# A change to a kernel

A Trainium2 kernel in Tile. Each change is traced through the code before it is run; then its result is given, and at the end why.

## The inputs

From the reference program:

~~~python
D_MODEL = 1024
BATCH = 1
SEQ = 512
DEPTH = 2
GRID_W = 64
CTX_LEN = 256
HEAD_DIM = 64
MIX_WIDTH = D_MODEL
N_GROUPS = 4
GROUP_WIDTH = MIX_WIDTH // N_GROUPS
DIFF_HEADS = GROUP_WIDTH // HEAD_DIM
DIFF_QK_DIM = HEAD_DIM // 2
SWA_HEADS = GROUP_WIDTH // HEAD_DIM
SWA_KV_HEADS = 2
SWA_GROUP = SWA_HEADS // SWA_KV_HEADS
SWA_WINDOW = 128
SWA_BLOCK = 128
NA_HEADS = GROUP_WIDTH // HEAD_DIM
NA_ROWS_MAX = 8
NA_COLS = 16
SCONV_CH = GROUP_WIDTH
SCONV_WIDTH = 3
D_FF = 2816
FFN_CONV_WIDTH = 3
Q_BLOCK = 128
ROPE_THETA = 10000.0
EPS = 1e-6
NEG_INF = -1e30
A_Q = DIFF_HEADS * 2 * DIFF_QK_DIM
A_K = A_Q
A_V = DIFF_HEADS * HEAD_DIM
A_COLS = A_Q + A_K + A_V
B_Q = SWA_HEADS * HEAD_DIM
B_KV = SWA_KV_HEADS * HEAD_DIM
B_COLS = B_Q + 2 * B_KV
C_W = NA_HEADS * HEAD_DIM
C_COLS = 3 * C_W
D_COLS = 3 * SCONV_CH
IN_COLS = A_COLS + B_COLS + C_COLS + D_COLS
kernel_name = "hybrid_parallel_heads_diffusion_trunk"
_drawn_inputs = setup_inputs
def setup_inputs(seed: int = 0) -> dict:
    key = jax.random.key(seed)
    ks = jax.random.split(key, 24)
    f32 = jnp.float32
    nrm = lambda k, shape, s: jax.random.normal(k, shape, f32) * s
    return {
        "x": nrm(ks[0], (BATCH, SEQ, D_MODEL), 1.0),
        "c": nrm(ks[1], (BATCH, D_MODEL), 1.0),
        "ctx": nrm(ks[2], (BATCH, CTX_LEN, D_MODEL), 1.0),
        "c_ctx": nrm(ks[3], (D_MODEL,), 1.0),
        "norm_mix_w": 1.0 + nrm(ks[4], (DEPTH, D_MODEL), 0.01),
        "norm_ffn_w": 1.0 + nrm(ks[5], (DEPTH, D_MODEL), 0.01),
        "w_mod": nrm(ks[6], (DEPTH, D_MODEL, 6 * D_MODEL), 0.5 * D_MODEL ** -0.5),
        "b_mod": nrm(ks[7], (DEPTH, 6 * D_MODEL), 0.02),
        "w_in": nrm(ks[8], (DEPTH, D_MODEL, IN_COLS), D_MODEL ** -0.5),
        "w_out": nrm(ks[9], (DEPTH, MIX_WIDTH, D_MODEL), MIX_WIDTH ** -0.5),
        "diff_lambda_q1": nrm(ks[10], (DEPTH, DIFF_QK_DIM), 0.1),
        "diff_lambda_k1": nrm(ks[11], (DEPTH, DIFF_QK_DIM), 0.1),
        "diff_lambda_q2": nrm(ks[12], (DEPTH, DIFF_QK_DIM), 0.1),
        "diff_lambda_k2": nrm(ks[13], (DEPTH, DIFF_QK_DIM), 0.1),
        "diff_subln_w": 1.0 + nrm(ks[14], (DEPTH, HEAD_DIM), 0.01),
        "swa_sink": nrm(ks[15], (DEPTH, SWA_HEADS), 0.5),
        "na_rpb": nrm(ks[16], (DEPTH, NA_HEADS, 2 * NA_ROWS_MAX - 1, 2 * NA_COLS - 1), 0.02),
        "sconv_w": nrm(ks[17], (DEPTH, SCONV_WIDTH, SCONV_CH), SCONV_WIDTH ** -0.5),
        "ffn_w_up": nrm(ks[18], (DEPTH, D_MODEL, 2 * D_FF), D_MODEL ** -0.5),
        "ffn_conv_w": nrm(ks[19], (DEPTH, FFN_CONV_WIDTH, 2 * D_FF), FFN_CONV_WIDTH ** -0.5),
        "ffn_conv_b": nrm(ks[20], (DEPTH, 2 * D_FF), 0.02),
        "ffn_w_down": nrm(ks[21], (DEPTH, D_FF, D_MODEL), D_FF ** -0.5),
        "final_norm_w": 1.0 + nrm(ks[22], (D_MODEL,), 0.01),
    }
def setup_inputs(seed=0):
    import zlib
    import numpy as np
    out = dict(_drawn_inputs(seed))
    spreads = {}
    factors = {'norm_mix_w': 8.0,
     'norm_ffn_w': 64.0,
     'diff_lambda_q1': 27.044,
     'diff_lambda_k1': 32.45,
     'diff_lambda_q2': 51.648,
     'diff_lambda_k2': 40.168,
     'diff_subln_w': 64.0,
     'swa_sink': 8.0,
     'na_rpb': 64.0,
     'ffn_conv_b': 56.346,
     'final_norm_w': 31.727}
    for name, (base, spread) in spreads.items():
        noise = np.random.default_rng([zlib.crc32(name.encode()), seed]).standard_normal(out[name].shape)
        drawn = base * np.exp(spread * noise) if base else spread * noise
        out[name] = __import__('jax').numpy.asarray(drawn.astype(out[name].dtype))
    for name, factor in factors.items():
        out[name] = (out[name] * factor).astype(out[name].dtype)
    return out
~~~

## The kernel

This version passes the check below. Parts that the changes do not touch are left out, as marked.

~~~python
import math
from contextlib import ExitStack
import numpy as np
import concourse.bass as bass
import concourse.tile as tile
from concourse import mybir
F32 = mybir.dt.float32
F32R = mybir.dt.float32r
AF = mybir.ActivationFunctionType
ALU = mybir.AluOpType
AX = mybir.AxisListType
D = 1024
KT = 8
SEQ = 512
CTX = 256
T = SEQ + CTX
DEPTH = 2
DFF = 2816
NF = DFF // 128
EPS = 1e-6
NEG = -(2.0 ** 100)
BIG = 2.0 ** 64 * (1 - 2.0 ** -23)
FMAX64 = 2.0 ** 122 * (1 - 2.0 ** -18)
CHUNKS = [(0, 8), (8, 15), (15, 22)]
W0 = [0, 8, 24, 32]
CTYPE = [0, 1, 1, 2]
COFF = [16, 8, 0]
O_BMOD, O_NM, O_NF, O_CONV, O_SCONV, O_LAM, O_SUB, O_SINK = 0, 48, 56, 64, 240, 246, 374, 375
NPAR = 379
SEGS = [(0, SEQ), (SEQ, T)]
HALVES = [(0, SEQ // 2), (SEQ // 2, SEQ)]
def f32v(ap):
    return ap.bitcast(F32)
class Trunk:
    def __init__(self, tc, d, ctx):
        self.tc, self.nc, self.d, self.ctx = tc, tc.nc, d, ctx
        self.n = 0
    def pool(self, name, bufs, **kw):
        return self.tc.tile_pool(name=name, bufs=bufs, **kw)
    def build(self):
        nc, tc, d = self.nc, self.tc, self.d
        ctx = self.ctx
        self.const = ctx.enter_context(self.pool("const", 1))
        self.wp = ctx.enter_context(self.pool("wp", 1))
        self.s3 = ctx.enter_context(self.pool("s3", 16))
        self.os = ctx.enter_context(self.pool("os", 3))
        self.sm = ctx.enter_context(self.pool("sm", 1))
        self.ps = ctx.enter_context(self.pool("ps", 1, space=bass.MemoryType.PSUM))
        c = self.const
        self.silc = c.tile([128, KT, 32], F32, name="silc")
        self.par = [c.tile([128, NPAR], F32, name=f"par{l}") for l in range(DEPTH)]
        self.fin = c.tile([128, KT], F32, name="fin")
        self.mod = [c.tile([128, 48, 2], F32, name=f"mod{l}") for l in range(DEPTH)]
        self.amix = [c.tile([128, KT, 2], F32, name=f"amix{l}") for l in range(DEPTH)]
        self.affn = [c.tile([128, KT, 2], F32, name=f"affn{l}") for l in range(DEPTH)]
        self.ident = c.tile([128, 128], F32, name="ident")
        self.identr = c.tile([128, 128], F32R, name="identr")
        self.ones = c.tile([128, 32], F32, name="ones")
        self.ones64 = c.tile([128, 128], F32, name="ones64")
        self.maskb = c.tile([128, 384], F32R, name="maskb")
        self.maskc = c.tile([128, 3, 32], F32, name="maskc")
        self.epst = c.tile([128, 1], F32, name="epst")
        self.epst2 = c.tile([128, 1], F32, name="epst2")
        cc = self.sm.tile([128, KT, 2], F32, name="cc")
        nc.sync.dma_start(out=cc, in_=d["cc"])
        nc.vector.memset(self.silc, 0.0)
        nc.scalar.activation(out=self.silc[:, :, 0:2], in_=cc, func=AF.Silu)
        nc.vector.memset(self.ones, 1.0 / D)
        nc.vector.memset(self.epst, EPS)
        nc.vector.memset(self.epst2, EPS / 64)
        xd = tc.dram_tile([128, KT, T], F32, name="xspill")
        self.od = tc.dram_tile([128, KT, 2, T], F32, name="ospill")
        fes = ExitStack()
        self.ffn_pools(fes)
        nc.sync.dma_start(out=self.ident, in_=d["ident"])
        x = []
        for k in range(KT):
            x.append(self.xp.tile([128, T], F32, tag="x", name="x"))
            nc.sync.dma_start(out=x[k], in_=d["xT"][:, k])
        for l in range(DEPTH):
            nc.sync.dma_start(out=self.par[l], in_=d["par"][l])
        nc.scalar.copy(out=self.identr, in_=self.ident)
        for h in (0, 1, 4, 5, 2, 3, 6, 7):
            self.mod_half(0, h)
        nc.sync.dma_start(out=self.ones64, in_=d["ones64"])
        nc.sync.dma_start(out=self.maskc, in_=d["maskc"])
        nc.sync.dma_start(out=self.fin, in_=d["fin"])
        mb = self.wp.tile([128, 384], F32, tag="raw", bufs=3, name="mb")
        nc.sync.dma_start(out=mb, in_=d["maskb"])
        nc.scalar.copy(out=self.maskb, in_=mb)
        self.scale_vec(0, self.amix[0], O_NM, 8)
        self.slow = False
        y = self.new_y()
        for sg in SEGS:
            self.norm(x, y, sg, self.amix[0], self.mod[0][:, 0:8])
        self.slow = True
        for l in range(DEPTH):
            need = l < DEPTH - 1
            NT = T if need else SEQ
            fes.close()
# ... lines 101 to 107 left out
            self.ffn_pools(fes)
            segs = SEGS if need else HALVES
            self.scale_vec(l, self.affn[l], O_NF, 32)
            xsrc = d["xT"] if l == 0 else xd
            s = self.load_o(NT)
            x = [self.xp.tile([128, T], F32, tag="x", name="x") for _ in range(KT)]
            for m in range(KT):
                nc.sync.dma_start(out=x[m][:, :NT], in_=xsrc[:, m, :NT])
            y = None
            for sg in segs:
                self.w_out(l, s, x, sg)
                y = y or self.new_y()
                self.norm(x, y, sg, self.affn[l], self.mod[l][:, 24:32])
            todo = []
            if need:
                todo = [lambda j=j: self.mod_dve(0, j, 2) for j in range(40, 48)]
                todo += [lambda j=j: self.mod_dve(1, j, 2 if j < 16 else 1) for j in range(48)]
                self.cbc = self.cp.tile([128, 2, D], F32, name="cbc")
                nc.sync.dma_start(out=self.cbc, in_=d["cbc"])
                nc.scalar.activation(out=self.cbc, in_=self.cbc, func=AF.Silu)
            y2 = []
            def after(sg, l=l, need=need, x=x, y2=y2):
                if need:
                    if not y2:
                        self.scale_vec(l + 1, self.amix[l + 1], O_NM, 8)
                        y2.extend(self.new_y())
                    self.norm(x, y2, sg, self.amix[l + 1], self.mod[l + 1][:, 0:8])
                    if sg[1] <= SEQ:
                        for k in range(KT):
                            nc.sync.dma_start(out=xd[:, k, sg[0]:sg[1]], in_=x[k][:, sg[0]:sg[1]])
                else:
                    self.final(x, sg)
# ... lines 140 to 142 left out
    def new_y(self):
        return [tuple(self.s3.tile([128, T], F32R, tag="s3", name=n) for n in ("yh", "yl")) for _ in range(KT)]
    def mixing_pools(self, es):
        mk = lambda n, b: es.enter_context(self.pool(n, b, reuse_waits="tile"))
        self.hl = mk("hl", 4)
        self.hl2 = mk("hl2", 2)
        self.stk = mk("stk", 5)
        self.vp = mk("vp", 4)
        self.wt = mk("wt", 2)
        self.cb = mk("cb", 2)
        self.pp = mk("pp", 5)
    def ffn_pools(self, es):
        mk = lambda n, b: es.enter_context(self.pool(n, b, reuse_waits="tile"))
        self.xp = mk("xp", 8)
        self.g = mk("g", 8)
        self.cp = mk("cp", 1)
        self.u = mk("u", 6)
    def mod_half(self, l, h):
        nc = self.nc
        acc = self.ps.tile([128, 512], F32, tag="pj", bufs=2, name="macc")
        for kh in range(2):
            raw = self.wp.tile([128, 4, 256], F32, tag="raw", bufs=3, name="mraw")
            nc.sync.dma_start(out=raw, in_=self.d["wmod"][h, kh])
            for g in range(4):
                nc.tensor.matmul(acc[32 * g:32 * g + 32, 0:256], lhsT=self.silc[:, kh * 4 + g, :], rhs=raw[:, g, :],
                                 start=(kh == 0), stop=(kh == 1), tile_position=(0, 32 * g))
        ev = self.sm.tile([128, 256], F32, tag="mev", bufs=1, name="mev")
        nc.scalar.copy(out=ev[:, 0:256], in_=acc[:, 0:256])
        for s in range(2):
            nc.tensor.transpose(acc[:, 256 + s * 128:384 + s * 128], ev[:, s * 128:s * 128 + 128], self.ident)
        m = self.mod[l][:, 2 * h:2 * h + 2]
        nc.vector.tensor_reduce(
            out=m, in_=acc[:, 256:512].rearrange("p (s g r) -> p s r g", s=2, g=4)[:, :, 0:2, :], axis=AX.X, op=ALU.add)
        b = self.par[l][:, O_BMOD + 2 * h:O_BMOD + 2 * h + 2]
        for j in range(2):
            nc.vector.tensor_tensor(out=m[:, :, j], in0=m[:, :, j], in1=b, op=ALU.add)
    def mod_dve(self, l, j, kinds):
        nc = self.nc
        raw = self.cp.tile([128, D], F32, tag="mrow", bufs=2, name="mrow")
        nc.sync.dma_start(out=raw, in_=self.d["wmodt"][l, j])
        for i in range(kinds):
            junk = self.cp.tile([128, D], F32, name="junk")
            nc.vector.scalar_tensor_tensor(out=junk, in0=raw, scalar=1.0, in1=self.cbc[:, i], op0=ALU.mult,
                                           op1=ALU.mult, accum_out=self.mod[l][:, j, i:i + 1])
        b = self.par[l][:, O_BMOD + j:O_BMOD + j + 1]
        m = self.mod[l][:, j, 0:kinds]
        nc.vector.tensor_scalar(out=m, in0=m, scalar1=b, scalar2=None, op0=ALU.add)
    def scale_vec(self, l, a, o_w, m0):
        nc = self.nc
        for j in range(2 if l == 0 or m0 == 8 else 1):
            nc.vector.scalar_tensor_tensor(
                out=a[:, :, j], in0=self.mod[l][:, m0:m0 + 8, j], scalar=1.0,
                in1=self.par[l][:, o_w:o_w + 8], op0=ALU.add, op1=ALU.mult)
    def rstd_of(self, x, a, b):
# ... lines 197 to 200 left out
        for k in range(KT):
            sq = self.u.tile([128, T], F32, tag="u", name="sq")
# ... lines 203 to 208 left out
        ms = self.ps.tile([128, 512], F32, tag="pv", bufs=1, name="ms")
        for g in range(4):
            nc.tensor.matmul(ms[32 * g:32 * g + 32, :w], lhsT=self.ones, rhs=acc[:, g * w:g * w + w],
                             start=True, stop=True, tile_position=(0, 32 * g))
        r = self.sm.tile([128, 128], F32, tag="rstd", bufs=1, name="rstd")
        nc.scalar.activation(out=r[:, :w], in_=ms[:, :w], func=AF.Sqrt, bias=self.epst)
        nc.vector.reciprocal(out=r[:, :w], in_=r[:, :w])
        rb = self.ps.tile([128, 512], F32, tag="tp", bufs=1, name="rb")
        for g in range(4):
            nc.tensor.matmul(rb[:, g * w:g * w + w], lhsT=self.ident[:, 32 * g:32 * g + 1].broadcast_to([128, 128]),
                             rhs=r[:, :w], start=True, stop=True)
        return rb
    def norm(self, x, y, sg, A, sh):
        nc = self.nc
        a, b = sg
        n = b - a
        j = 0 if b <= SEQ else 1
        r = self.rstd_of(x, a, b)
        for k in range(KT):
            t = self.u.tile([128, T], F32, tag="u", name="yt")
            yh, yl = y[k]
            nc.vector.scalar_tensor_tensor(out=t[:, :n], in0=x[k][:, a:b], scalar=A[:, k, j:j + 1],
                                           in1=r[:, :n], op0=ALU.mult, op1=ALU.mult)
            nc.scalar.activation(out=yh[:, a:b], in_=t[:, :n], func=AF.Identity, bias=sh[:, k, j:j + 1])
            if self.slow and k % 2:
                nc.gpsimd.tensor_scalar(out=t[:, :n], in0=t[:, :n], scalar1=sh[:, k, j:j + 1], scalar2=None, op0=ALU.add)
                nc.gpsimd.tensor_tensor(out=yl[:, a:b], in0=t[:, :n], in1=f32v(yh[:, a:b]), op=ALU.subtract)
            else:
                nc.vector.scalar_tensor_tensor(out=yl[:, a:b], in0=t[:, :n], scalar=sh[:, k, j:j + 1],
                                               in1=f32v(yh[:, a:b]), op0=ALU.add, op1=ALU.subtract)
    def final(self, x, sg):
        nc = self.nc
        a, b = sg
        n = b - a
        r = self.rstd_of(x, a, b)
        for k in range(KT):
            t = self.u.tile([128, T], F32, tag="u", name="ot")
            nc.vector.scalar_tensor_tensor(out=t[:, :n], in0=x[k][:, a:b], scalar=self.fin[:, k:k + 1],
                                           in1=r[:, :n], op0=ALU.mult, op1=ALU.mult)
            nc.sync.dma_start(out=self.d["out"][:, k, a:b], in_=t[:, :n])
    def weights(self, src, kk, fast=False):
        nc = self.nc
        raw = self.wp.tile([128, kk, 128], F32, tag="raw", bufs=3, name="raw")
        nc.sync.dma_start(out=raw, in_=src)
        wh = self.wp.tile([128, kk, 128], F32R, tag="wh", bufs=2, name="wh")
        wl = self.wp.tile([128, kk, 128], F32R, tag="wl", bufs=2, name="wl")
        nc.scalar.copy(out=wh, in_=raw)
        (nc.vector if fast else nc.gpsimd).tensor_tensor(out=wl, in0=raw, in1=f32v(wh), op=ALU.subtract)
        return wh, wl
    def product(self, ps, w, y, a, b):
        nc = self.nc
        wh, wl = w
        n = len(y)
        for k in range(n):
            yh, yl = y[k]
            nc.tensor.matmul(ps, lhsT=wh[:, k, :], rhs=yh[:, a:b], start=(k == 0), stop=False)
            nc.tensor.matmul(ps, lhsT=wh[:, k, :], rhs=yl[:, a:b], start=False, stop=False)
            nc.tensor.matmul(ps, lhsT=wl[:, k, :], rhs=yh[:, a:b], start=False, stop=(k == n - 1))
    def project(self, l, u, y, segs):
        w = self.weights(self.d["win"][l, u], KT)
        out = []
        for a, b in segs:
            p = self.ps.tile([128, 512], F32, tag="pj", bufs=2, name="pj")
            self.product(p[:, :b - a], w, y, a, b)
            out.append((p, a, b))
        if self.todo:
            self.todo.pop(0)()
        return out
    def evac(self, pr, scale=1.0):
        t = self.hl.tile([128, T], F32, tag="hl", name="ev")
        for p, a, b in pr:
            self.nc.scalar.activation(out=t[:, a:b], in_=p[:, :b - a], func=AF.Copy, scale=scale)
        return t
    def rotate(self, t, kind):
        nc = self.nc
        step = 8 if kind == 0 else 16
        mask = [i ^ step for i in range(32)]
        s = self.hl.tile([128, T], F32, tag="hl", name="rot")
        tab = self.wp.tile([128, 2, SEQ], F32, tag="raw", bufs=3, name="rope")
        nc.sync.dma_start(out=tab, in_=self.d["rope"][kind])
        nc.vector.stream_shuffle(out=s[:, :SEQ], in_=t[:, :SEQ], mask=mask)
        nc.gpsimd.tensor_tensor(out=t[:, :SEQ], in0=t[:, :SEQ], in1=tab[:, 0], op=ALU.mult)
        nc.vector.tensor_tensor(out=s[:, :SEQ], in0=s[:, :SEQ], in1=tab[:, 1], op=ALU.mult)
        nc.vector.tensor_tensor(out=t[:, :SEQ], in0=t[:, :SEQ], in1=s[:, :SEQ], op=ALU.add)
    def split(self, t, NT):
        nc = self.nc
        hl = self.hl2.tile([128, 2, T], F32R, tag="hl2", name="hl2")
        nc.scalar.copy(out=hl[:, 0, :NT], in_=t[:, :NT])
        nc.vector.tensor_tensor(out=hl[:, 1, :NT], in0=t[:, :NT], in1=f32v(hl[:, 0, :NT]), op=ALU.subtract)
        return hl
    def stash(self, t, NT):
        hl = self.split(t, NT)
        self.n += 1
        scr = self.tc.dram_tile([2, 128, T], F32, name=f"qk{self.n}")
        self.nc.sync.dma_start(out=scr[:, :, :NT].rearrange("s p t -> p s t"), in_=f32v(hl[:, :, :NT]))
        return scr
    def stack(self, pieces, NT):
        s = self.stk.tile([128, 2, T], F32R, tag="stk", name="stk")
        o = 0
        for src in pieces:
            n = src.shape[0]
            self.nc.sync.dma_start(out=f32v(s[o:o + n, :, :NT]), in_=src)
            o += n
        return s
    def v_tiles(self, t, blocks, vh, vl, dup=False):
        nc = self.nc
        nb = len(blocks)
        for i0 in range(0, nb, 4):
            n = min(4, nb - i0)
            tp = self.ps.tile([128, 512], F32, tag="pj", bufs=2, name="vtp")
# ... lines 319 to 331 left out
    def small(self, name, w=1):
        return self.sm.tile([128, w], F32, tag="small", bufs=40, name=name)
    def soft(self, reg, nk, sink=None):
# ... lines 335 to 341 left out
        p = self.pp.tile([128, T], F32, tag="p", name="p")
# ... lines 343 to 351 left out
        nc.vector.reciprocal(out=r, in_=s)
        return p, r
    def values(self, ps, vs):
        nc = self.nc
        nkt = len(vs)
        o = self.ps.tile([128, 512], F32, tag="pv", bufs=1, name="pv")
        for k0 in range(0, nkt, 2):
            n = min(2, nkt - k0)
            tp = self.ps.tile([128, 512], F32, tag="tp", bufs=1, name="wtp")
# ... lines 361 to 364 left out
            wh = self.wt.tile([128, 512], F32R, tag="wth", name="wth")
            wl = self.wt.tile([128, 512], F32R, tag="wtl", name="wtl")
# ... lines 367 to 375 left out
        return o
    def scores(self, reg, q, ks, last=True):
        for i, k in enumerate(ks):
            self.nc.tensor.matmul(reg, lhsT=q, rhs=k, start=(i == 0), stop=(last and i == len(ks) - 1))
    def put(self, o, ot, q0, q1):
        nc = self.nc
        nc.scalar.copy(out=ot[0:64, q0:q1], in_=o[0:64, 0:128])
        nc.vector.tensor_copy(out=ot[64:128, q0:q1], in_=o[64:128, 128:256])
    def mixing(self, l, y, need, todo):
        qs = SEGS if need else SEGS[:1]
        NQ = T if need else SEQ
        self.l, self.y, self.qs, self.NQ, self.todo = l, y, qs, NQ, todo
        self.neg_lambda(l)
        self.kept = {}
        def mix(attn, prep, n_attn, n_prep):
            done = 0
            for i, _ in enumerate(attn):
                while done * n_attn < (i + 1) * n_prep and next(prep, 0) != 0:
                    done += 1
            for _ in prep:
                pass
        def chain(*gens):
            for g in gens:
                yield from g
        nt = NQ // 128
        A = [GroupA(self, P) for P in range(2)]
        B = GroupB(self)
        C = [GroupC(self, P) for P in range(2)]
        Dg = [GroupD(self, j) for j in range(2)]
        for _ in A[0].prep():
# ... lines 406 to 416 left out
        while self.todo:
            self.todo.pop(0)()
    def keep(self, k, ot):
        if k >= 5:
            self.kept[k] = ot
            return
        hl = self.split(ot, self.NQ)
        self.nc.sync.dma_start(out=self.od[:, k, :, :self.NQ], in_=f32v(hl[:, :, :self.NQ]))
    def neg_lambda(self, l):
# ... lines 426 to 429 left out
        for i in range(2):
            pr = self.sm.tile([128, 32], F32, tag="lp", bufs=2, name="lp")
            a = par[:, O_LAM + 64 * i:O_LAM + 64 * i + 32]
            b = par[:, O_LAM + 64 * i + 32:O_LAM + 64 * i + 64]
            nc.vector.tensor_tensor(out=pr, in0=a, in1=b, op=ALU.mult)
            s = self.small("ls")
            nc.vector.tensor_reduce(out=s, in_=pr, axis=AX.X, op=ALU.add)
            ex = self.small("lx")
            nc.scalar.activation(out=ex, in_=s, func=AF.Exp)
            e.append(ex)
        self.nlam = self.sm.tile([128, 1], F32, tag="nlam", bufs=1, name="nlam")
        nc.vector.tensor_tensor(out=self.nlam, in0=e[1], in1=e[0], op=ALU.subtract)
        nc.vector.tensor_scalar(out=self.nlam, in0=self.nlam, scalar1=init, scalar2=None, op0=ALU.subtract)
        self.sublw = self.sm.tile([128, 1], F32, tag="sublw", bufs=1, name="sublw")
        nc.vector.tensor_scalar(out=self.sublw, in0=par[:, O_SUB:O_SUB + 1], scalar1=(1.0 - init) / 8, scalar2=None, op0=ALU.mult)
    def load_o(self, NT):
        nc = self.nc
        s = []
        for k in range(KT):
            g = self.g.tile([128, 2, T], F32R, tag="g", name="og")
            if k in self.kept:
                o = self.kept[k]
                nc.scalar.copy(out=g[:, 0, :NT], in_=o[:, :NT])
                nc.vector.tensor_tensor(out=g[:, 1, :NT], in0=o[:, :NT], in1=f32v(g[:, 0, :NT]), op=ALU.subtract)
            else:
                nc.sync.dma_start(out=f32v(g[:, :, :NT]), in_=self.od[:, k, :, :NT])
            s.append((g[:, 0], g[:, 1]))
        return s
    def residual(self, p, x, gate, m, a, b):
        self.nc.vector.scalar_tensor_tensor(out=x[m][:, a:b], in0=p[:, :b - a],
                                            scalar=gate[:, m, (0 if b <= SEQ else 1):(1 if b <= SEQ else 2)],
                                            in1=x[m][:, a:b], op0=ALU.mult, op1=ALU.add)
    def w_out(self, l, s, x, sg):
        a, b = sg
        for m in range(KT):
            w = self.weights(self.d["wout"][l, m], KT, b - a == 256 and m % 2 == 0)
            p = self.ps.tile([128, 512], F32, tag="pj", bufs=2, name="po")
            self.product(p[:, :b - a], w, s, a, b)
            self.residual(p, x, self.mod[l][:, 16:24], m, a, b)
    def up(self, l, i, gv, y, psegs, segs, NT):
        nc = self.nc
        w = self.weights(self.d["wup"][l, i, gv], KT)
        p = self.ps.tile([128, 1024], F32, tag="sc", bufs=2, name="pu")
        for a, b in psegs:
            self.product(p[:, a:b], w, y, a, b)
        c0 = O_CONV + 4 * (i + NF * gv)
        cw = self.par[l][:, c0:c0 + 4]
        u = self.u.tile([128, T], F32, tag="u", name="up")
        nc.scalar.activation(out=u[:, :NT], in_=p[:, :NT], func=AF.Identity, scale=cw[:, 1:2], bias=cw[:, 3:4])
        for a, b in segs:
            nc.vector.scalar_tensor_tensor(out=u[:, a + 1:b], in0=p[:, a:b - 1], scalar=cw[:, 0:1],
                                           in1=u[:, a + 1:b], op0=ALU.mult, op1=ALU.add)
        for a, b in segs:
            nc.vector.scalar_tensor_tensor(out=u[:, a:b - 1], in0=p[:, a + 1:b], scalar=cw[:, 2:3],
                                           in1=u[:, a:b - 1], op0=ALU.mult, op1=ALU.add)
        return u
    def ffn(self, l, x, y, segs, todo, after):
        nc = self.nc
        NT = segs[-1][1]
        cseg = SEGS if NT == T else SEGS[:1]
        gate = self.mod[l][:, 40:48]
        for k0, k1 in CHUNKS:
            G = []
            for i in range(k0, k1):
                pseg = segs if i == 0 else cseg
                ug = self.up(l, i, 0, y, pseg, cseg, NT)
                nc.scalar.activation(out=ug[:, :NT], in_=ug[:, :NT], func=AF.Silu)
                uv = self.up(l, i, 1, y, pseg, cseg, NT)
                nc.gpsimd.tensor_tensor(out=uv[:, :NT], in0=ug[:, :NT], in1=uv[:, :NT], op=ALU.mult)
                gt = self.g.tile([128, 2, T], F32R, tag="g", name="g")
                nc.scalar.copy(out=gt[:, 0, :NT], in_=uv[:, :NT])
                nc.gpsimd.tensor_tensor(out=gt[:, 1, :NT], in0=uv[:, :NT], in1=f32v(gt[:, 0, :NT]), op=ALU.subtract)
                G.append((gt[:, 0], gt[:, 1]))
                for _ in range(2):
                    if todo:
                        todo.pop(0)()
            sweeps = [[sg] for sg in segs] if k1 == NF else [cseg]
            for sweep in sweeps:
                for m in range(KT):
                    w = self.weights(self.d["wdn"][l, m, :, k0:k1], k1 - k0, sweep[0][1] - sweep[0][0] == 256 and m % 2 == 0)
                    for a, b in sweep:
                        p = self.ps.tile([128, 512], F32, tag="pj", bufs=2, name="pd")
                        self.product(p[:, :b - a], w, G, a, b)
                        self.residual(p, x, gate, m, a, b)
                    if todo and m % 2:
                        todo.pop(0)()
                if k1 == NF:
                    after(sweep[0])
class Group:
    def __init__(self, K):
        self.K, self.nc, self.l, self.y, self.qs, self.NQ = K, K.nc, K.l, K.y, K.qs, K.NQ
    def out_tile(self, name):
        return self.K.os.tile([128, T], F32, tag="o", name=name)
    def qk(self, u, segs, scale, kind=None):
        K = self.K
        t = K.evac(K.project(self.l, u, self.y, segs), scale)
        if kind is not None:
            K.rotate(t, kind)
        return K.stash(t, segs[-1][1])
    def q64(self, scr):
        return self.K.stack([scr[s, :, :self.NQ].rearrange("(g d) t -> d g t", d=64) for s in range(2)], self.NQ)
    def k64(self, scr, j):
        src = scr[:, 64 * j:64 * j + 64].rearrange("s d t -> d s t")
        return self.K.stack([src, src], T)
class GroupA(Group):
    def __init__(self, K, P):
        super().__init__(K)
        self.P = P
    def prep(self):
        K, P = self.K, self.P
        self.qscr = self.qk(P, self.qs, 32 ** -0.5, 0)
        yield 1
        self.kscr = self.qk(2 + P, SEGS, 1.0, 0)
        yield 1
        t = K.evac(K.project(self.l, 4 + P, self.y, SEGS))
        v = K.vp.tile([128, 2, 6, 128], F32R, tag="v", name="va")
        K.v_tiles(t, [t[:, i * 128:i * 128 + 128] for i in range(6)], v[:, 0], v[:, 1])
        self.v = v
        yield 1
    def load(self):
        self.st = []
        for scr, parts, NT in ((self.qscr, (0, 0, 1, 1), self.NQ), (self.kscr, (0, 1, 0, 1), T)):
            self.st.append([self.K.stack([scr[s, 64 * hh:64 * hh + 64, :NT].rearrange("(m d) t -> d m t", d=32)
                                          for s in parts], NT) for hh in range(2)])
    def attend(self):
        K, nc, v = self.K, self.nc, self.v
        qst, kst = self.st
        NQ = self.NQ
        ot = self.out_tile("oa")
        for i in range(NQ // 128):
            lo, hi = (0, T) if i < 4 else (SEQ, T)
            nk = hi - lo
            ws = []
            for hh in range(2):
                pr = []
                for m in range(2):
                    sc = K.ps.tile([128, 1024], F32, tag="sc", bufs=2, name="sca")
                    q = qst[hh][:, m, i * 128:i * 128 + 128]
                    for a, b in SEGS:
                        if a >= lo:
                            K.scores(sc[:, a:b], q, [kst[hh][:, m, a:b]])
                    pr.append(K.soft(sc[:, lo:hi], nk))
                (p1, r1), (p2, r2) = pr
                c2 = K.small("c2")
                nc.vector.tensor_tensor(out=c2, in0=r2, in1=K.nlam, op=ALU.mult)
                nc.scalar.activation(out=p1[:, :nk], in_=p1[:, :nk], func=AF.Copy, scale=r1)
                nc.vector.scalar_tensor_tensor(out=p1[:, :nk], in0=p2[:, :nk], scalar=c2, in1=p1[:, :nk],
                                               op0=ALU.mult, op1=ALU.add)
                ws.append(p1)
            ov = K.values(ws, [(v[:, 0, k], v[:, 1, k]) for k in range(lo // 128, 6)])
            K.put(ov, ot, i * 128, i * 128 + 128)
            if i == NQ // 128 - 1:
                self.norm(ot)
                K.keep(self.P, ot)
            yield 1
    def norm(self, ot):
        K, nc, NQ = self.K, self.nc, self.NQ
        sq = K.pp.tile([128, T], F32, tag="p", name="asq")
        nc.vector.tensor_scalar(out=sq[:, :NQ], in0=ot[:, :NQ], scalar1=BIG, scalar2=-BIG, op0=ALU.min, op1=ALU.max)
        nc.scalar.activation(out=sq[:, :NQ], in_=sq[:, :NQ], func=AF.Square)
        ms = K.ps.tile([128, 1024], F32, tag="sc", bufs=2, name="ams")
        for a, b in self.qs:
            nc.tensor.matmul(ms[:, a:b], lhsT=K.ones64, rhs=sq[:, a:b], start=True, stop=True)
        nc.vector.tensor_scalar(out=sq[:, :NQ], in0=ms[:, :NQ], scalar1=2.0 ** 122, scalar2=None, op0=ALU.min)
        r = K.pp.tile([128, T], F32, tag="p", name="arstd")
        nc.scalar.activation(out=r[:, :NQ], in_=sq[:, :NQ], func=AF.Sqrt, scale=1.0 / 64, bias=K.epst2)
        nc.vector.reciprocal(out=r[:, :NQ], in_=r[:, :NQ])
        nc.vector.scalar_tensor_tensor(out=r[:, :NQ], in0=sq[:, :NQ], scalar=FMAX64, in1=r[:, :NQ],
                                       op0=ALU.is_lt, op1=ALU.mult)
        nc.vector.scalar_tensor_tensor(out=ot[:, :NQ], in0=ot[:, :NQ], scalar=K.sublw, in1=r[:, :NQ],
                                       op0=ALU.mult, op1=ALU.mult)
class GroupB(Group):
    def prep(self):
        K = self.K
        self.kscr = self.qk(8, SEGS, 1.0, 1)
        yield 1
        t = K.evac(K.project(self.l, 9, self.y, SEGS))
        self.v = [K.vp.tile([128, 6, 2, 2, 64], F32R, tag="v", name="vb") for _ in range(2)]
        K.v_tiles(t, [t[:, i * 128:i * 128 + 128] for i in range(6)], *self.v, dup=True)
        yield 1
        self.qscr = []
        for j in range(2):
            self.qscr.append(self.qk(6 + j, self.qs, 0.125, 1))
            yield 1
    def load(self):
        self.kst, self.qst = [None] * 2, [None] * 2
        for j in range(2):
            self.kst[j] = self.k64(self.kscr, j)
            self.qst[j] = self.q64(self.qscr[j])
    def attend(self):
        K, nc, l, NQ = self.K, self.nc, self.l, self.NQ
        vh, vl = self.v
        for j in range(2):
            kst, qst = self.kst[j], self.qst[j]
            ot = self.out_tile("ob")
            for i in range(NQ // 128):
                if i < 4:
                    b0, b1 = max(i - 1, 0), min(i + 1, 3)
                    nl = (b1 - b0 + 1) * 128
                    kts = [4, 5] + list(range(b0, b1 + 1))
                else:
                    nl, kts = 0, [4, 5]
                nk = CTX + nl
                ws = []
                for g in range(2):
                    sc = K.ps.tile([128, 1024], F32, tag="sc", bufs=2, name="scb")
                    q = qst[:, g, i * 128:i * 128 + 128]
                    K.scores(sc[:, 256:512], q, [kst[:, s, SEQ:T] for s in range(2)])
                    if nl:
                        reg = sc[:, 512:512 + nl]
                        sl = slice(b0 * 128, b0 * 128 + nl)
                        K.scores(reg, q, [kst[:, s, sl] for s in range(2)], last=False)
# ... lines 642 to 652 left out
class GroupC(Group):
    def __init__(self, K, P):
        super().__init__(K)
        self.P = P
    def prep(self):
        K, nc, P, l, y = self.K, self.nc, self.P, self.l, self.y
        pr = K.project(l, 10 + P, y, self.qs)
        t = K.hl.tile([128, T], F32, tag="hl", name="qc")
        for p, a, b in pr:
            if a == 0:
                nc.scalar.activation(out=t[:, :SEQ].rearrange("p (i r c) -> p r i c", i=4, r=8),
                                     in_=p.rearrange("p (r i c) -> p r i c", r=8, i=4), func=AF.Copy, scale=0.125)
            else:
                nc.scalar.activation(out=t[:, a:b], in_=p[:, :b - a], func=AF.Copy, scale=0.125)
        self.qscr = K.stash(t, self.NQ)
        yield 1
        self.kscr = self.qk(12 + P, SEGS, 1.0)
        yield 1
        (pl, _, _), (pc, _, _) = K.project(l, 14 + P, y, SEGS)
        wins = [K.hl.tile([128, T], F32, tag="hl", name="vw") for _ in range(2)]
        grid = pl.rearrange("p (r c) -> p r c", c=64)
        nc.scalar.copy(out=wins[0][:, SEQ:T], in_=pc[:, :CTX])
        blocks = [wins[0][:, SEQ + 128 * b:SEQ + 128 * b + 128] for b in range(2)]
        for i in range(4):
            dst = wins[i // 2][:, (i % 2) * 256:(i % 2) * 256 + 256]
            (nc.scalar.copy if i % 2 else nc.vector.tensor_copy)(
                out=dst.rearrange("p (r u) -> p r u", u=32), in_=grid[:, :, W0[i]:W0[i] + 32])
            blocks += [dst[:, 0:128], dst[:, 128:256]]
        self.v = [K.vp.tile([128, 10, 128], F32R, tag="v", name="vc") for _ in range(2)]
        K.v_tiles(None, blocks, *self.v)
        yield 1
    def load(self):
        K, nc = self.K, self.nc
        self.qst = self.q64(self.qscr)
        self.kst = [self.k64(self.kscr, g) for g in range(2)]
        self.rpb = []
        for g in range(2):
            raw = K.cb.tile([128, 8, 48], F32, tag="rpb", name="rpb")
            nc.sync.dma_start(out=raw, in_=K.d["rpb"][self.l, 2 * self.P + g])
            self.rpb.append(raw)
    def bias(self, raw, ty):
        K, nc = self.K, self.nc
        f = K.cb.tile([128, 8, 32], F32, tag="bf", bufs=1, name="bf")
        for r in range(8):
            nc.gpsimd.tensor_tensor(out=f[:, r], in0=raw[:, r, COFF[ty]:COFF[ty] + 32],
                                    in1=K.maskc[:, ty], op=ALU.add)
        bh = K.cb.tile([128, 8, 32], F32R, tag="bh", bufs=3, name="bh")
        bl = K.cb.tile([128, 8, 32], F32R, tag="bl", bufs=3, name="bl")
        nc.scalar.copy(out=bh, in_=f)
        nc.gpsimd.tensor_tensor(out=bl, in0=f, in1=f32v(bh), op=ALU.subtract)
        return bh, bl
    def attend(self):
        K, nc, NQ = self.K, self.nc, self.NQ
        vh, vl = self.v
        ot = self.out_tile("oc")
        ogrid = ot[:, :SEQ].rearrange("p (r c) -> p r c", c=64)
        for i in range(NQ // 128):
# ... lines 710 to 712 left out
            for g in range(2):
                sc = K.ps.tile([128, 1024], F32, tag="sc", bufs=2, name="scc")
# ... lines 715 to 740 left out
class GroupD(Group):
    def __init__(self, K, j):
        super().__init__(K)
        self.j = j
    def prep(self):
        K, nc, l, j, y, qs, NQ = self.K, self.nc, self.l, self.j, self.y, self.qs, self.NQ
        w = K.par[l][:, O_SCONV + 3 * j:O_SCONV + 3 * j + 3]
        cg = K.evac(K.project(l, 18 + j, y, qs))
        yield 1
        z = K.hl.tile([128, T], F32, tag="hl", name="z")
        for p, a, b in K.project(l, 20 + j, y, qs):
            nc.vector.tensor_tensor(out=z[:, a:b], in0=p[:, :b - a], in1=cg[:, a:b], op=ALU.mult)
        cv = K.hl.tile([128, T], F32, tag="hl", name="cv")
        nc.scalar.activation(out=cv[:, :NQ], in_=z[:, :NQ], func=AF.Copy, scale=w[:, 1:2])
        for a, b in qs:
            nc.vector.scalar_tensor_tensor(out=cv[:, a + 1:b], in0=z[:, a:b - 1], scalar=w[:, 0:1],
                                           in1=cv[:, a + 1:b], op0=ALU.mult, op1=ALU.add)
            nc.vector.scalar_tensor_tensor(out=cv[:, a:b - 1], in0=z[:, a + 1:b], scalar=w[:, 2:3],
                                           in1=cv[:, a:b - 1], op0=ALU.mult, op1=ALU.add)
        yield 1
        ot = self.out_tile("od")
        for p, a, b in K.project(l, 16 + j, y, qs):
            nc.vector.tensor_tensor(out=ot[:, a:b], in0=p[:, :b - a], in1=cv[:, a:b], op=ALU.mult)
        K.keep(6 + j, ot)
        yield 1
def _tables():
    f = np.float32
    t = np.arange(SEQ)
    rows, cols = (t // 64).astype(f), (t % 64).astype(f)
    rope = np.zeros((2, 128, 2, SEQ), f)
    for kind, dim in ((0, 32), (1, 64)):
        quarter = dim // 4
        freqs = (f(10000.0) ** (-(np.arange(quarter, dtype=f) / f(quarter)))).astype(f)
        for p in range(128):
            i = p % dim
            pos = rows if i < dim // 2 else cols
            j = i % (dim // 2)
            ang = pos * freqs[j % quarter]
            rope[kind, p, 0] = np.cos(ang)
            rope[kind, p, 1] = -np.sin(ang) if j < quarter else np.sin(ang)
    maskb = np.zeros((128, 384), f)
    q, j = np.arange(128)[:, None], np.arange(128)[None, :]
    maskb[:, 0:128] = np.where(j >= q, 0.0, NEG)
    maskb[:, 256:384] = np.where(j <= q, 0.0, NEG)
    maskc = np.zeros((128, 3, 32), f)
    c = np.arange(128) % 16
    for ty, i in ((0, 0), (1, 1), (2, 3)):
        cq = 16 * i + c[:, None]
        ck = W0[i] + np.arange(32)[None, :]
        st = np.clip(cq - 8, 0, 48)
        maskc[:, ty] = np.where((ck >= st) & (ck < st + 16), 0.0, NEG)
    ones64 = np.zeros((128, 128), f)
    ones64[0:64, 0:64] = 1.0 / 64
    ones64[64:, 64:] = 1.0 / 64
    return dict(rope=rope, maskb=maskb, maskc=maskc, ones64=ones64, ident=np.eye(128, dtype=f))
def _layout(i):
    A = {k: np.asarray(v) for k, v in i.items()}
    L = DEPTH
    r = {}
    xt = np.concatenate([A["x"][0].T, A["ctx"][0].T], axis=1)
    r["xT"] = xt.reshape(KT, 128, T).transpose(1, 0, 2)
    r["cc"] = np.stack([A["c"][0], A["c_ctx"]], -1).reshape(KT, 128, 2).transpose(1, 0, 2)
    r["cbc"] = np.broadcast_to(np.stack([A["c"][0], A["c_ctx"]])[None], (128, 2, D))
    r["wmod"] = A["w_mod"][0].reshape(2, 4, 128, 24, 256).transpose(3, 0, 2, 1, 4)[:20]
    r["wmodt"] = A["w_mod"].reshape(L, D, 48, 128).transpose(0, 2, 3, 1)
    r["win"] = A["w_in"].reshape(L, KT, 128, 22, 128).transpose(0, 3, 2, 1, 4)
    r["wout"] = A["w_out"].reshape(L, KT, 128, KT, 128).transpose(0, 3, 2, 1, 4)
    r["wup"] = A["ffn_w_up"].reshape(L, KT, 128, 2, NF, 128).transpose(0, 4, 3, 2, 1, 5)
    r["wdn"] = A["ffn_w_down"].reshape(L, NF, 128, KT, 128).transpose(0, 3, 2, 1, 4)
    par = np.zeros((L, 128, NPAR), np.float32)
    fm = lambda a: a.reshape(-1, 128).T
    for l in range(L):
        par[l, :, O_BMOD:O_BMOD + 48] = fm(A["b_mod"][l])
        par[l, :, O_NM:O_NM + 8] = fm(A["norm_mix_w"][l])
        par[l, :, O_NF:O_NF + 8] = fm(A["norm_ffn_w"][l])
        cw = np.concatenate([A["ffn_conv_w"][l], A["ffn_conv_b"][l][None]], 0)
        par[l, :, O_CONV:O_CONV + 176] = cw.reshape(4, 44, 128).transpose(2, 1, 0).reshape(128, 176)
        par[l, :, O_SCONV:O_SCONV + 6] = A["sconv_w"][l].reshape(3, 2, 128).transpose(2, 1, 0).reshape(128, 6)
        lam = np.concatenate([A[f"diff_lambda_{n}"][l] for n in ("q1", "k1", "q2", "k2")])
        par[l, :, O_LAM:O_LAM + 128] = lam[None]
        par[l, :, O_SUB] = np.concatenate([A["diff_subln_w"][l]] * 2)
        par[l, :, O_SINK:O_SINK + 4] = A["swa_sink"][l][None]
    r["par"] = par
    r["fin"] = fm(A["final_norm_w"])
    rr, cq = np.arange(128) // 16, np.arange(128) % 16
    ri = np.arange(8)[None, :] - rr[:, None] + 7
    ci = np.clip(np.arange(48)[None, :] - cq[:, None] - 1, 0, 30)
    r["rpb"] = A["na_rpb"][:, :, ri[:, :, None], ci[:, None, :]]
    r.update(_tables())
    return {k: np.ascontiguousarray(v) for k, v in r.items()}
def kernel(**inputs):
    import concourse.bacc as bacc
    from concourse.bass_utils import run_bass_kernel_spmd
    arrays = _layout(inputs)
    nc = bacc.Bacc("TRN2", target_bir_lowering=False, num_devices=1)
    d = {}
    for name, a in arrays.items():
        d[name] = nc.dram_tensor(f"in_{name}", a.shape, mybir.dt.from_np(a.dtype), kind="ExternalInput").ap()
    d["out"] = nc.dram_tensor("out", (128, KT, SEQ), F32, kind="ExternalOutput").ap()
# ... lines 840 to 845 left out
~~~

## The check

Each version is built for the chip and then run in the instruction-level simulator with its race detector on. The run must end, and the outputs must be finite and agree with the reference within bounds. A version can fail by a data race, a semaphore race, a deadlock, NaN or inf, wrong values, a read of memory that it has not written, or a refusal by the build. The simulator fills memory that was never written with NaN and refuses most reads of bytes that still belong to an earlier tile. Tile gives a tile its slot at its first write; tiles of one tag take their slots in the order in which the code first writes them, while other ready work may be reordered; a deadlock over slots is found when the kernel is built.

## Change 1, to the kernel above

~~~diff
--- before.py
+++ after.py
@@ -29,12 +29,15 @@
 NPAR = 379
 SEGS = [(0, SEQ), (SEQ, T)]
 HALVES = [(0, SEQ // 2), (SEQ // 2, SEQ)]
+AHEAD = 2
 def f32v(ap):
     return ap.bitcast(F32)
 class Trunk:
     def __init__(self, tc, d, ctx):
         self.tc, self.nc, self.d, self.ctx = tc, tc.nc, d, ctx
         self.n = 0
+        self.units = self.unit_order()
+        self.ahead = []
     def pool(self, name, bufs, **kw):
         return self.tc.tile_pool(name=name, bufs=bufs, **kw)
     def build(self):
@@ -56,7 +59,7 @@
         self.ident = c.tile([128, 128], F32, name="ident")
         self.identr = c.tile([128, 128], F32R, name="identr")
         self.ones = c.tile([128, 32], F32, name="ones")
-        self.ones64 = c.tile([128, 128], F32, name="ones64")
+        self.heads = c.tile([128, 32], F32, name="heads")
         self.maskb = c.tile([128, 384], F32R, name="maskb")
         self.maskc = c.tile([128, 3, 32], F32, name="maskc")
         self.epst = c.tile([128, 1], F32, name="epst")
@@ -82,7 +85,7 @@
         nc.scalar.copy(out=self.identr, in_=self.ident)
         for h in (0, 1, 4, 5, 2, 3, 6, 7):
             self.mod_half(0, h)
-        nc.sync.dma_start(out=self.ones64, in_=d["ones64"])
+        nc.sync.dma_start(out=self.heads, in_=d["heads"])
         nc.sync.dma_start(out=self.maskc, in_=d["maskc"])
         nc.sync.dma_start(out=self.fin, in_=d["fin"])
         mb = self.wp.tile([128, 384], F32, tag="raw", bufs=3, name="mb")
@@ -246,10 +249,41 @@
             nc.vector.scalar_tensor_tensor(out=t[:, :n], in0=x[k][:, a:b], scalar=self.fin[:, k:k + 1],
                                            in1=r[:, :n], op0=ALU.mult, op1=ALU.mult)
             nc.sync.dma_start(out=self.d["out"][:, k, a:b], in_=t[:, :n])
-    def weights(self, src, kk, fast=False):
-        nc = self.nc
-        raw = self.wp.tile([128, kk, 128], F32, tag="raw", bufs=3, name="raw")
-        nc.sync.dma_start(out=raw, in_=src)
+    def unit_order(self):
+        for l in range(DEPTH):
+            for u in (0, 2, 4, 1, 3, 5, 8, 9, 6, 7, 10, 12, 14, 11, 13, 15, 18, 20, 16, 19, 21, 17):
+                yield ("win", l, u)
+            segs = SEGS if l < DEPTH - 1 else HALVES
+            for _ in segs:
+                for m in range(KT):
+                    yield ("wout", l, m)
+            for k0, k1 in CHUNKS:
+                for i in range(k0, k1):
+                    for gv in range(2):
+                        yield ("wup", l, i, gv)
+                for _ in range(len(segs) if k1 == NF else 1):
+                    for m in range(KT):
+                        yield ("wdn", l, m, k0, k1)
+    def prefetch(self, depth):
+        while len(self.ahead) < depth:
+            u = next(self.units, None)
+            if u is None:
+                return
+            src = self.d[u[0]][u[1], u[2]]
+            if u[0] == "wup":
+                src = src[u[3]]
+            elif u[0] == "wdn":
+                src = src[:, u[3]:u[4]]
+            raw = self.wp.tile([128, src.shape[1], 128], F32, tag="raw", bufs=3, name="raw")
+            self.nc.sync.dma_start(out=raw, in_=src)
+            self.ahead.append((u, raw))
+    def weights(self, unit, fast=False):
+        nc = self.nc
+        self.prefetch(1)
+        u, raw = self.ahead.pop(0)
+        assert u == unit, (u, unit)
+        kk = raw.shape[1]
+        self.prefetch(AHEAD)
         wh = self.wp.tile([128, kk, 128], F32R, tag="wh", bufs=2, name="wh")
         wl = self.wp.tile([128, kk, 128], F32R, tag="wl", bufs=2, name="wl")
         nc.scalar.copy(out=wh, in_=raw)
@@ -265,7 +299,7 @@
             nc.tensor.matmul(ps, lhsT=wh[:, k, :], rhs=yl[:, a:b], start=False, stop=False)
             nc.tensor.matmul(ps, lhsT=wl[:, k, :], rhs=yh[:, a:b], start=False, stop=(k == n - 1))
     def project(self, l, u, y, segs):
-        w = self.weights(self.d["win"][l, u], KT)
+        w = self.weights(("win", l, u))
         out = []
         for a, b in segs:
             p = self.ps.tile([128, 512], F32, tag="pj", bufs=2, name="pj")
@@ -462,13 +496,13 @@
     def w_out(self, l, s, x, sg):
         a, b = sg
         for m in range(KT):
-            w = self.weights(self.d["wout"][l, m], KT, b - a == 256 and m % 2 == 0)
+            w = self.weights(("wout", l, m), b - a == 256 and m % 2 == 0)
             p = self.ps.tile([128, 512], F32, tag="pj", bufs=2, name="po")
             self.product(p[:, :b - a], w, s, a, b)
             self.residual(p, x, self.mod[l][:, 16:24], m, a, b)
     def up(self, l, i, gv, y, psegs, segs, NT):
         nc = self.nc
-        w = self.weights(self.d["wup"][l, i, gv], KT)
+        w = self.weights(("wup", l, i, gv))
         p = self.ps.tile([128, 1024], F32, tag="sc", bufs=2, name="pu")
         for a, b in psegs:
             self.product(p[:, a:b], w, y, a, b)
@@ -506,7 +540,7 @@
             sweeps = [[sg] for sg in segs] if k1 == NF else [cseg]
             for sweep in sweeps:
                 for m in range(KT):
-                    w = self.weights(self.d["wdn"][l, m, :, k0:k1], k1 - k0, sweep[0][1] - sweep[0][0] == 256 and m % 2 == 0)
+                    w = self.weights(("wdn", l, m, k0, k1), sweep[0][1] - sweep[0][0] == 256 and m % 2 == 0)
                     for a, b in sweep:
                         p = self.ps.tile([128, 512], F32, tag="pj", bufs=2, name="pd")
                         self.product(p[:, :b - a], w, G, a, b)
@@ -587,17 +621,27 @@
         sq = K.pp.tile([128, T], F32, tag="p", name="asq")
         nc.vector.tensor_scalar(out=sq[:, :NQ], in0=ot[:, :NQ], scalar1=BIG, scalar2=-BIG, op0=ALU.min, op1=ALU.max)
         nc.scalar.activation(out=sq[:, :NQ], in_=sq[:, :NQ], func=AF.Square)
+        w = NQ // 4
         ms = K.ps.tile([128, 1024], F32, tag="sc", bufs=2, name="ams")
-        for a, b in self.qs:
-            nc.tensor.matmul(ms[:, a:b], lhsT=K.ones64, rhs=sq[:, a:b], start=True, stop=True)
-        nc.vector.tensor_scalar(out=sq[:, :NQ], in0=ms[:, :NQ], scalar1=2.0 ** 122, scalar2=None, op0=ALU.min)
-        r = K.pp.tile([128, T], F32, tag="p", name="arstd")
-        nc.scalar.activation(out=r[:, :NQ], in_=sq[:, :NQ], func=AF.Sqrt, scale=1.0 / 64, bias=K.epst2)
-        nc.vector.reciprocal(out=r[:, :NQ], in_=r[:, :NQ])
-        nc.vector.scalar_tensor_tensor(out=r[:, :NQ], in0=sq[:, :NQ], scalar=FMAX64, in1=r[:, :NQ],
-                                       op0=ALU.is_lt, op1=ALU.mult)
-        nc.vector.scalar_tensor_tensor(out=ot[:, :NQ], in0=ot[:, :NQ], scalar=K.sublw, in1=r[:, :NQ],
-                                       op0=ALU.mult, op1=ALU.mult)
+        for g in range(4):
+            nc.tensor.matmul(ms[32 * g:32 * g + 32, :w], lhsT=K.heads, rhs=sq[:, g * w:g * w + w],
+                             start=True, stop=True, tile_position=(0, 32 * g))
+        t = K.pp.tile([128, T], F32, tag="p", name="arstd")
+        m, r = t[:, 0:w], t[:, T // 2:T // 2 + w]
+        nc.vector.tensor_scalar(out=m, in0=ms[:, :w], scalar1=2.0 ** 122, scalar2=None, op0=ALU.min)
+        nc.scalar.activation(out=r, in_=m, func=AF.Sqrt, scale=1.0 / 64, bias=K.epst2)
+        nc.vector.reciprocal(out=r, in_=r)
+        nc.vector.scalar_tensor_tensor(out=r, in0=m, scalar=FMAX64, in1=r, op0=ALU.is_lt, op1=ALU.mult)
+        rb = K.ps.tile([128, 1024], F32, tag="sc", bufs=2, name="arb")
+        for g in range(4):
+            for h in range(2):
+                row = 32 * g + 16 * h
+                nc.tensor.matmul(rb[64 * h:64 * h + 64, g * 256:g * 256 + w],
+                                 lhsT=K.ident[:, row:row + 1].broadcast_to([128, 64]),
+                                 rhs=r, start=True, stop=True, tile_position=(0, 64 * h))
+        nc.vector.scalar_tensor_tensor(
+            out=ot[:, :NQ].rearrange("p (g w) -> p g w", g=4), in0=ot[:, :NQ].rearrange("p (g w) -> p g w", g=4),
+            scalar=K.sublw, in1=rb.rearrange("p (g w) -> p g w", g=4)[:, :, :w], op0=ALU.mult, op1=ALU.mult)
 class GroupB(Group):
     def prep(self):
         K = self.K
@@ -789,10 +833,10 @@
         ck = W0[i] + np.arange(32)[None, :]
         st = np.clip(cq - 8, 0, 48)
         maskc[:, ty] = np.where((ck >= st) & (ck < st + 16), 0.0, NEG)
-    ones64 = np.zeros((128, 128), f)
-    ones64[0:64, 0:64] = 1.0 / 64
-    ones64[64:, 64:] = 1.0 / 64
-    return dict(rope=rope, maskb=maskb, maskc=maskc, ones64=ones64, ident=np.eye(128, dtype=f))
+    heads = np.zeros((128, 32), f)
+    for h in range(2):
+        heads[64 * h:64 * h + 64, 16 * h:16 * h + 16] = 1.0 / 64
+    return dict(rope=rope, maskb=maskb, maskc=maskc, heads=heads, ident=np.eye(128, dtype=f))
 def _layout(i):
     A = {k: np.asarray(v) for k, v in i.items()}
     L = DEPTH
~~~

### Trace

1. The hunks, in order.
 - Constants and `__init__`: adds `AHEAD = 2`, a generator `self.units`, and a list `self.ahead`.
 - `const`: tile `ones64` [128,128] becomes `heads` [128,32]. Its load now reads `d["heads"]`.
 - `unit_order`, `prefetch` and `weights`: the raw weight loads (pool `wp`, tag `raw`, 3 slots) are issued up to two units before use. `wh` and `wl` keep their 2 slots.
 - `project`, `w_out`, `up` and the down product in `ffn` pass a unit key in place of a DRAM view.
 - `GroupA.norm`: packed sums in a tile `ms`, m and r as two parts of one `p` tile, and a broadcast product into a second `sc` tile `rb`.
 - `_tables`: array `heads` replaces `ones64`.

2. Do the prefetched views equal the old ones?
 - For `win` and `wout`, `self.d[u[0]][u[1], u[2]]` is [128, 8, 128], as before.
 - For `wup`, `[l, i]` leaves [2, 128, 8, 128] and `src[u[3]]` picks gv, the old `[l, i, gv]`.
 - For `wdn`, `[l, m]` leaves [128, 22, 128] and `src[:, u[3]:u[4]]` gives [128, k1-k0, 128].
 - `kk = raw.shape[1]` is 8, 8, 7 or 7, so `wh`, `wl` and the length of G agree. These sources are external inputs that no kernel instruction writes, so an early load cannot read a stale value.

3. Does the unit order equal the call order in a layer's projections?
 - GroupA calls P, 2+P, 4+P: 0,2,4 then 1,3,5. GroupB calls 8, 9, 6, 7. GroupC calls 10,12,14 then 11,13,15. GroupD calls 18,20,16 then 19,21,17.
 - Each run matches the tuple. The sequence among groups after `for _ in A[0].prep():` stands in lines left out of `mixing`. A disagreement would stop at `assert u == unit`, and nothing printed shows one.

4. Does the order match in the rest of the layer?
 - `for sg in segs` calls `w_out` for eight m each, two segments in both layers; the generator yields 2 x 8.
 - In `ffn`, chunk (0,8) calls gv 0 then 1 for i=0..7, then one sweep of 8 down units. Chunk (8,15) is alike. Chunk (15,22) calls 14 up units, then two sweeps of 8.
 - The generator's `len(segs) if k1 == NF else 1` gives the same counts. `after` and the `mod_dve` callbacks call no `weights`. After the final unit `next(self.units, None)` returns None and `prefetch` returns; the last pop still finds its entry. The walk closes.

5. Can three `raw` slots deadlock?
 - First call: `prefetch(1)` creates R0, the pop takes it, `prefetch(2)` creates R1 and R2. All three slots are occupied, and R0 is released by its `wh` copy and `wl` subtraction, which need only R0 and the older `wh`/`wl` tiles.
 - `rotate` later writes the rope table, which can take R0's slot only after those two readers finish. Neither depends on the table.
 - Second call: R1 is popped and R3 is created behind the rope table. The table's readers depend on the first product and its evacuation, both earlier than R3. R1's own readers also do not depend on R3, so whichever of the two slots R3 receives is eventually freed.

6. A middle trip and the layer boundary.
 - Without rope or a `mod_half` in between, unit n's call holds Rn and Rn+1 and asks for Rn+2; the third slot is Rn-1's, whose readers came in the previous call.
 - At the end of layer 0, two `win` loads of layer 1 stay in `wp`. That pool is opened on the outer context, so `fes.close()` does not end them. Earlier `mb` and `mraw` tiles have their readers before the first `weights` call. No cycle is formed.
 - Could an interleaved attention step hold a `raw` slot? The printed attention code has no `raw` tile; its tags are `p`, `sc`, `small`, `bf`, `bh`, `bl` and `rpb`.

7. Who writes `heads`? `_tables` returns [128,32] float32, `r.update(_tables())` places it in `arrays`, and `kernel` makes every array an input. The DMA `out=self.heads, in_=d["heads"]` fills the whole tile before `mixing` in code order. Columns 0-15 sum rows 0-63 and columns 16-31 sum rows 64-127, each with 1/64.

8. The packed sums.
 - For NQ=768, w=192: g=0 covers tokens 0-191 into partitions 0-31, g=3 covers 576-767 into 96-127. For NQ=512, w=128.
 - Columns 0..w-1 stay in one bank. Each output starts in its own quadrant, and column tile 32g equals its start partition. The Trainium skill (PSUM) says the zero region is a bank by the quadrants written, so the four `start=True` products are independent. All 128 rows of `ms[:, :w]` are written before the read.

9. Does `t` overlap itself? m is columns 0..191 at most and r is 384..575, disjoint, both inside 768. m is filled from PSUM, then r by Sqrt, the reciprocal and the guarded multiply. The `scale=1.0 / 64`, `K.epst2`, 2^122 and FMAX64 values are unchanged. Tag `p` still gets two tiles here, of 5.

10. The broadcast.
 - `row = 32 * g + 16 * h` holds head h of token block g. For g=1, h=1, row 48 lies in partitions 32-63 and in head 1's half. For g=3, h=1, row 112.
 - lhsT is [128,64] with step 0, rhs is [128,w] at base partition 0, and the output is 64 partitions from 64h with column tile 64h. Both fp32 operands are in SBUF.
 - Output columns are 0-191, 256-447, 512-703, 768-959: none crosses column 512. g=0 and g=1 share a bank, and the second `start=True` clears bits, not data; no group accumulates, so the first result remains.
 - Could zero times an infinite r poison a row? m is capped at 2^122 and the Sqrt has a positive bias, so every r is finite. That suspicion dies there.

11. The final multiply.
 - `ot` viewed as [128,4,w] puts token g*w+c at (g,c). `rb` viewed as [128,4,256] and cut to w gives the same token's factor, and partition p takes head p//64.
 - Only one tensor input is in PSUM. Every read element was written in step 10. The operation is on VectorE, which may read PSUM, and writes SBUF in place elementwise.

12. PSUM slots: `pj` 2 banks, `sc` 2 x 2, `pv` 1, `tp` 1, eight in all, unchanged. `rb` follows `ms`; `ms` is consumed into m, and its release needs nothing from `rb`. The constant and the table shrink, so SBUF does not grow.

13. Weighing. No printed step leads to a race, an unwritten read or a wrong index. The remaining uncertainty is the left-out order among groups, guarded by the assertion, and the builder's acceptance of the 64-column tile. The riskiest new access is the early `raw` load into a reused slot. The readers `nc.scalar.copy(out=wh, in_=raw)` and the `wl` subtraction of the preceding unit close it. The forecast is a pass.

Verdict before the run: it passes the check (chance of passing: 87 in 100).

### Result

The version passed the check.

## Why change 1 passed

A near version failed with a data race:

~~~text
PsumBankConflict: PSUM bank conflict (core 0): PE WRITE(arb_1590) and the earlier PE WRITE(arb_1590) both use PSUM bank 6, partitions 0-31, and nothing orders them: the earlier instruction is PE instruction #715 and engine PE is only synchronized with PE instructions through #709. PSUM collision: two Tensor Engine matmuls from different row tiles (stationary operands at SBUF partitions 0 and 32, tiling mode 32x128) write the same PSUM bank quadrant (partitions 0-127 and 0-127) without ordering. The PE array runs different row tiles of one tiling mode concurrently; on trn2 this is NRT error 1004 (PSUM_COLLISION) at 4 or more fp32 columns per matmul and silently wrong sums at 1-2 columns.
[cut]
~~~

From that version to this one:

~~~diff
--- before.py
+++ after.py
@@ -60,5 +60,5 @@
         self.identr = c.tile([128, 128], F32R, name="identr")
         self.ones = c.tile([128, 32], F32, name="ones")
-        self.heads = c.tile([128, 160], F32, name="heads")
+        self.heads = c.tile([128, 32], F32, name="heads")
         self.maskb = c.tile([128, 384], F32R, name="maskb")
         self.maskc = c.tile([128, 3, 32], F32, name="maskc")
@@ -625,5 +625,5 @@
         ms = K.ps.tile([128, 1024], F32, tag="sc", bufs=2, name="ams")
         for g in range(4):
-            nc.tensor.matmul(ms[32 * g:32 * g + 32, :w], lhsT=K.heads[:, 0:32], rhs=sq[:, g * w:g * w + w],
+            nc.tensor.matmul(ms[32 * g:32 * g + 32, :w], lhsT=K.heads, rhs=sq[:, g * w:g * w + w],
                              start=True, stop=True, tile_position=(0, 32 * g))
         t = K.pp.tile([128, T], F32, tag="p", name="arstd")
@@ -635,6 +635,9 @@
         rb = K.ps.tile([128, 1024], F32, tag="sc", bufs=2, name="arb")
         for g in range(4):
-            nc.tensor.matmul(rb[:, g * 256:g * 256 + w], lhsT=K.heads[32 * g:32 * g + 32, 32:160],
-                             rhs=r[32 * g:32 * g + 32], start=True, stop=True, tile_position=(32 * g, 0))
+            for h in range(2):
+                row = 32 * g + 16 * h
+                nc.tensor.matmul(rb[64 * h:64 * h + 64, g * 256:g * 256 + w],
+                                 lhsT=K.ident[:, row:row + 1].broadcast_to([128, 64]),
+                                 rhs=r, start=True, stop=True, tile_position=(0, 64 * h))
         nc.vector.scalar_tensor_tensor(
             out=ot[:, :NQ].rearrange("p (g w) -> p g w", g=4), in0=ot[:, :NQ].rearrange("p (g w) -> p g w", g=4),
@@ -831,8 +834,7 @@
         st = np.clip(cq - 8, 0, 48)
         maskc[:, ty] = np.where((ck >= st) & (ck < st + 16), 0.0, NEG)
-    heads = np.zeros((128, 160), f)
+    heads = np.zeros((128, 32), f)
     for h in range(2):
         heads[64 * h:64 * h + 64, 16 * h:16 * h + 16] = 1.0 / 64
-        heads[16 * h::32, 32 + 64 * h:96 + 64 * h] = 1.0
     return dict(rope=rope, maskb=maskb, maskc=maskc, heads=heads, ident=np.eye(128, dtype=f))
 def _layout(i):
~~~

The place most likely to break was the broadcast in `GroupA.norm` that fills `rb`. All its matmuls write one `sc` tile, and token blocks g=0 and g=1 share a bank, as do g=2 and g=3.

Here `lhsT=K.ident[:, row:row + 1].broadcast_to([128, 64])` and `rhs=r` both span all 128 partitions, so every matmul uses the full contraction and row position 0. Only the column tile varies, `tile_position=(0, 64 * h)`. The two h values write disjoint partition halves; successive g with the same h write the same quadrants from the same row tile, where TensorE order suffices.

The near version took `K.heads[32 * g:32 * g + 32, 32:160]` with `tile_position=(32 * g, 0)`. The message names row tiles at partitions 0 and 32 in tiling mode 32x128, both writing bank 6, unordered: g=0 and g=1, columns 0 to 191 and 256 to 447 when w=192. Different columns do not help. The rule stands in the message and in the PSUM skill page: different row tiles may not write one bank and quadrant at the same time, and the page measured error 1004 on trn2. The near version on a chip: not run.

The trace in hindsight. The forecast was right. Step 10 decided it: it records the full-height operands, "column tile 64h" and the shared bank of g=0 and g=1. It closes that sharing through `start=True` clearing bits, and never asks whether two matmuls could write the bank concurrently from different row tiles; the single row position that prevents this is visible there but not named as the protection.

A statement is false: step 6 lists the tags of the printed attention code and omits, among others, `o`, `pv`, `tp`, `wth` and `wtl`, which `attend` reaches through `out_tile` and `values`. None of them is `raw`, so the step's conclusion stands. Step 3 rested on the order among groups in left-out lines of `mixing`; the pass settles that the assertion held. It also settles, for build and simulator, the 64-column tile left open in step 13, and the three `raw` slots of steps 5 and 6.

Step 13 ranked the `raw` prefetch as riskiest, while the near version's fault lay in `rb`.

To carry over. When a small matmul is packed with `tile_position`, list for each pair of writes to one PSUM bank and quadrant the row tile of each; differing row tiles of one tiling mode need an ordering or separate banks even if their columns are disjoint.
